# A change to a kernel

A Trainium2 kernel in raw Bass. Each change is traced through the code before it is run; then its result is given, and at the end why.

## The inputs

From the reference program:

~~~python
D_MODEL = 1024
BATCH = 1
SEQ = 256
DEPTH = 2
D_MIX = D_MODEL
HEAD_DIM = 64
M_WIDTH = D_MIX // 2
M_HEAD_DIM = 128
M_HEADS = M_WIDTH // M_HEAD_DIM
M_CHUNK = 64
CONV_W = 4
B_WIDTH = D_MIX // 4
B_HEADS = B_WIDTH // HEAD_DIM
MOBA_BLOCK = 256
MOBA_TOPK = 3
N_WIDTH = D_MIX // 4
N_HEADS = N_WIDTH // HEAD_DIM
CMP_LEN = 32
CMP_STRIDE = 16
CMP_HIDDEN = 128
SEL_BLOCK = 64
SEL_TOPK = 16
WINDOW = 512
Q_BLOCK = 64
D_FF = 4 * D_MODEL
ROPE_THETA = 500000.0
ROT_DIM = HEAD_DIM // 4
NORM_EPS = 1e-6
NEG = -1e30
BIG = 1e9
SPLITS = ((M_WIDTH,) * 4 + (M_HEADS, M_HEADS)
          + (B_WIDTH,) * 3
          + (N_WIDTH,) + (HEAD_DIM,) * 6
          + (3 * N_HEADS,))
D_IN = sum(SPLITS)
SPLIT_POINTS = tuple(int(v) for v in np.cumsum(SPLITS)[:-1])
CHUNK = 64
Q_BLOCK_2 = 128
N_HEADS_DIFF = 4
DIFF_V_DIM = 2 * HEAD_DIM
N_HEADS_SB = 8
N_HEADS_FOX = 8
W_DIFF = N_HEADS_DIFF * DIFF_V_DIM
W_SB = N_HEADS_SB * HEAD_DIM
W_FOX = N_HEADS_FOX * HEAD_DIM
def setup_inputs(seed=0):
    out = dict(first_inputs(seed))
    for name, value in second_inputs(seed + 1).items():
        if name != "x":
            out[name + "_2"] = value
    return out
def setup_inputs(seed=0):
    import zlib
    import numpy as np
    out = dict(_drawn_inputs(seed))
    spreads = {}
    factors = {'m_norm': 4.388,
     'moba_qk_norm': 8.0,
     'nsa_q_norm': 8.0,
     'nsa_k_norm': 8.0,
     'cmp_pe': 8.0,
     'diff_subln_2': 7.181,
     'pre_norm_2': 2.988,
     'post_norm_2': 4.612}
    for name, (base, spread) in spreads.items():
        noise = np.random.default_rng([zlib.crc32(name.encode()), seed]).standard_normal(out[name].shape)
        drawn = base * np.exp(spread * noise) if base else spread * noise
        out[name] = __import__('jax').numpy.asarray(drawn.astype(out[name].dtype))
    for name, factor in factors.items():
        out[name] = (out[name] * factor).astype(out[name].dtype)
    return out
~~~

## The kernel

This version passes the check below. Parts that the changes do not touch are left out, as marked.

~~~python
from contextlib import ExitStack
import numpy as np
import concourse.bass as bass
from concourse import mybir
F32 = mybir.dt.float32
F32R = mybir.dt.float32r
BF16 = mybir.dt.bfloat16
ALU = mybir.AluOpType
ACT = mybir.ActivationFunctionType
AX = mybir.AxisListType
LOG_EXP = "natural_log_exp_and_others"
P = 128
T = 256
NT = T // P
# ... lines 15 to 71 left out
def hybrid_blocks(nc, x, w_in, b_if, conv_qk, m_norm, moba_qk_norm, nsa_q_norm, nsa_k_norm, cmp_pe,
# ... lines 73 to 80 left out
    def use(key, bank):
        bank_of[key], nth[key] = bank, uses[bank]
        uses[bank] += 1
        at_unit[key] = len(units)
    def done(key):
        at_unit[key] = len(units)
    def unit(key, src, split=True, closes=None, lo_on="vector", place=True):
# ... lines 88 to 95 left out
    def norm_turn(n, i, u):
        use(("norm", n, i, u), 4 + 2 * u + i)
# ... lines 98 to 100 left out
    def proj_unit(b, l, w, j, bp, q, cols, lo_on, place=True):
        n = min(512, cols - 512 * j)
        src = w[256 * q:256 * q + 256, 512 * j:512 * j + n].rearrange("(k p) c -> p k c", p=P)
        for i in range(2):
            if q == 0:
                use(("proj", b, l, j, i), 2 * (bp % 2) + i)
        unit(("proj", b, l, j, q), src, closes=("proj", b, l, j, 1) if q == 3 else None, lo_on=lo_on, place=place)
        if q == 3:
            done(("proj", b, l, j, 0))
            done(("proj", b, l, j, 1))
    def out_unit(name, w, f, first, last, place=True):
        if first:
            for a in range(4):
                use((*name, "acc", a), a)
        unit((*name, "unit", f), w[P * f:P * f + P, :].unsqueeze(1), closes=(*name, "acc", 3) if last else None, place=place)
    def tail(name, w, fs, n, order):
        first = len(units)
        for f in fs:
            out_unit(name, w, f, False, f == fs[-1], place=False)
        for c, a in enumerate(order):
            step("tail", *name, a)
            at_unit[(*name, "acc", a)] = first + 1 if c < 3 else len(units)
            if n is not None:
                step("to_norm", *name, a, n)
                if 1 <= c < 3:
                    norm_turn(n, order[c - 1] // 2, order[c - 1] % 2)
                    at_unit[steps[-1]] = first + 1
        if n is not None:
            norm_turn(n, order[2] // 2, order[2] % 2)
    def head_steps(name, h, stage, groups_of):
        if stage == "S" and h % 2 == 0:
            for c in range(2):
# ... lines 133 to 138 stand in the diff
                use((*name, "O", g), 7)
            if r == groups_of - 1:
                done((*name, "O", g))
        step(*name, stage, h)
    def stick_steps(l, h, stage):
        if stage == "Z":
            use(("stick", l, "Z", h), 4 + h % 3)
        elif stage == "R":
            use(("stick", l, "R", h), 4 + h % 3)
        elif stage == "V":
            if h % 4 == 0:
                use(("stick", l, "O", h // 4), 7)
            if h % 4 == 3:
                done(("stick", l, "O", h // 4))
        step("stick", l, stage, h)
    def single(bank, *key):
        use(key, bank)
        step(*key)
    for l in range(L):
# ... lines 158 to 164 left out
        def heads1(p):
            for stage, lag in (("V", 4), ("T", 2), ("E", 1), ("S", 0)):
                for h in range(12):
                    if stage == "V" and h > 8:
                        lag = 3
                    first = start[h - h % 2] if stage in ("E", "S") else start[h]
                    if first + lag == p:
                        head_steps(("att1", l), h, stage, 4)
        def m_scores(h, b):
            single(b, "mlstm", l, "S", h)
        def m_values(h, b):
            single(b, "mlstm", l, "O", h)
# ... lines 177 to 180 left out
        for bp, j in enumerate(PROJ1):
            for q in range(4):
# ... lines 183 to 224 left out
                if p == 16:
                    use(("hidden", l), 2)
# ... lines 227 to 232 left out
                if p == 18:
                    cmp_unit(1, 1)
                    done(("hidden", l))
# ... lines 236 to 279 left out
        def ff1(t):
            for i in range(2):
                use(("ff1", l, t, i), 4 + 2 * (t % 2) + i)
# ... lines 283 to 289 left out
            for i in range(2):
                done(("ff1", l, t, i))
# ... lines 292 to 299 left out
        ff2(7)
        tail(("ff2", l), w_ff2[l], (29, 30, 31), 2 * l + 2, (0, 2, 1, 3))
    for l in range(L):
        steps = timeline[1][l]
        if l > 0:
            norm_turn(5, 0, 0)
            norm_turn(5, 0, 1)
            first = len(units)
            for q in range(3):
                proj_unit(1, l, w_in_2[l], 0, 0, q, 6144, "vector", place=False)
            step("proj_tile", 1, l, 0)
            step("post_norm", l - 1, 1)
            for u in range(2):
# ... lines 313 to 323 stand in the diff
            for stage, lag in (("V", 4), ("R", 3), ("K", 1), ("Z", 0)):
                for h in range(8):
                    if int(26 + 1.5 * h) + lag == p:
                        stick_steps(l, h, stage)
            if p == 1:
                step("stats", 4 + l)
            if p == 5:
                single(0, "r_row", 4 + l)
            if p == 6:
                single(1, "forget_f", l)
                step("forget_log", l)
            if p == 8:
                step("rope2", l)
# ... lines 337 to 370 left out
    with ExitStack() as ctx:
        def sb(name, shape, dt=F32):
            return ctx.enter_context(nc.sbuf_tensor(name, shape, dt))
        def sem(name):
            return ctx.enter_context(nc.semaphore(name))
        bank = [ctx.enter_context(nc.psum_tensor(f"bank{b}", [P, 512], F32)) for b in range(8)]
        bank_filled = [sem(f"bank_filled{b}") for b in range(8)]
        bank_freed = [sem(f"bank_freed{b}") for b in range(8)]
# ... lines 379 to 396 left out
        probs = sb("probs", [P, 3, 384])
# ... lines 398 to 419 left out
        o_tmp = sb("o_tmp", [P, 512])
# ... lines 421 to 429 left out
        def few(*shape):
            n = int(np.prod(shape))
            a = small[:, at[0]:at[0] + n]
            at[0] += n
            return shaped(a, shape)
        def part(lo, *shape):
            return shaped(arena[:, lo:lo + int(np.prod(shape))], shape)
        def exact(name, base, lo, *shape):
            return nc.alloc_sbuf_tensor_at(name, [P, *shape], F32R, offset=base + 4 * lo)
        ss, ms, rstd = few(3 * L, NT), few(3 * L, NT), few(3 * L, NT)
        y_sum, y_mean, y_rs = few(NT), few(NT), few(NT)
        half_neg = few(8)
        v_ss, v_ms, v_r, v_t = few(NT, NVEC), few(NT, NVEC), few(NT, NVEC), few(NT, NVEC)
        gif, g_e, g_lf, g_F, g_a, m_tok, e_m, m_den = (few(NT, 8) for _ in range(8))
# ... lines 444 to 449 stand in the diff
        lam, y_ss = few(4), few(4)
        r_diag = part(6144, NT, P)
        rest = part(0, NT, RESTW)
        squares = part(2856, NT, NVEC, HD)
        conv_in = part(2856, KD, T + 3)
        h_num = part(2856, NT, MH, 129)
        m_probs = part(3888, 2, 384)
        p_cmpT = part(4928, NT, P)
        intra = part(5672, MH, 384)
        o_gate = part(7208, NT, MH, P)
        v_aug = part(8232, NT, MH, 130)
        m_qk = xn[:, :, :].rearrange("p i (c t) -> p (i c) t", t=T)
        u_hi = [exact(f"u_hi{b}", arena_at, 2048 * b, 4, T) for b in range(2)]
# ... lines 463 to 470 left out
        y_diff = xn[:, :, 0:512].rearrange("p i (h d) -> p i h d", d=P)
# ... lines 472 to 477 left out
        prm_rows = o_tmp[:, 0:2 * P]
# ... lines 479 to 483 left out
        raw_arrived = [sem(f"raw_arrived{s}") for s in range(SLOTS)]
        unit_done = sem("unit_done")
        hi_ready = sem("hi_ready")
        lo_ready = {"vector": sem("lo_ready_vector"), "pool": sem("lo_ready_pool")}
        x_loaded = [sem(f"x_loaded{h}") for h in range(2)]
        prm_rows_loaded, post_loaded = sem("prm_rows_loaded"), sem("post_loaded")
        const_loaded, ident_loaded, gain_loaded = sem("const_loaded"), sem("ident_loaded"), sem("gain_loaded")
        bif_loaded, g_loaded, w2c_loaded, m_gain_loaded = sem("bif_loaded"), sem("g_loaded"), sem("w2c_loaded"), sem("m_gain_loaded")
        selector_loaded, second_loaded, warm_set = sem("selector_loaded"), sem("second_loaded"), sem("warm_set")
        rows_cleared = sem("rows_cleared")
        first_gain = [sem(f"first_gain{h}") for h in range(2)]
        diag_ready = sem("diag_ready")
        half_neg_set = sem("half_neg_set")
        out_stored = sem("out_stored")
        vector_step, scalar_step, pool_step = sem("vector_step"), sem("scalar_step"), sem("pool_step")
        x_tile_ready, sumsq_ready, rstd_ready, xn_ready = sem("x_tile_ready"), sem("sumsq_ready"), sem("rstd_ready"), sem("xn_ready")
        turned_hi = sem("turned_hi")
        gate_abs, gate_log = sem("gate_abs"), sem("gate_log")
        squared, vec_ms, vec_rstd, vec_ready = sem("squared"), sem("vec_ms"), sem("vec_rstd"), sem("vec_ready")
        logf_ready, a_ready, m_ready = sem("logf_ready"), sem("a_ready"), sem("m_ready")
        conv_done, conv_silu = sem("conv_done"), sem("conv_silu")
        exponent_ready, intra_exp, intra_masked = sem("exponent_ready"), sem("intra_exp"), sem("intra_masked")
        m_col_ready, stabilizer = sem("m_col_ready"), sem("stabilizer")
        blocks_ready, hid_exp, hid_ready = sem("blocks_ready"), sem("hid_exp"), sem("hid_ready")
        kc_ms, kc_rstd, kc_ready = sem("kc_ms"), sem("kc_rstd"), sem("kc_ready")
        cmp_shifted, cmp_exp, cmp_ready = sem("cmp_shifted"), sem("cmp_exp"), sem("cmp_ready")
# ... lines 510 to 516 stand in the diff
        copied, sel_ready = sem("copied"), sem("sel_ready")
        lam_dots, lam_exp = sem("lam_dots"), sem("lam_exp")
        stick_log = sem("stick_log")
        y_sumsq, y_ms, y_rstd = sem("y_sumsq"), sem("y_ms"), sem("y_rstd")
        def filled(eng, key):
            eng.wait_ge(bank_filled[bank_of[key]], nth[key] + 1)
        def drained(eng, key):
            eng.wait_ge(bank_freed[bank_of[key]], nth[key] + 1)
        def released(eng, n):
            u = units[n]
            if u["closes"] is None:
                eng.wait_ge(unit_done, u["n_done"])
            else:
                filled(eng, u["closes"])
# ... lines 531 to 533 left out
        def heads_of(kind, l):
# ... lines 535 to 544 left out
            if kind == "diff":
# ... lines 546 to 549 left out
        GROUPS = {"att1": 4, "diff": 2, "fox": 4}
        def nth_head(kind, l, h):
            return {"att1": 12 * l, "diff": 24 + 16 * l, "fox": 32 + 16 * l}[kind] + h + 1
        block = ctx.enter_context(nc.Block())
        @block.sync
        def _(sp):
            def wide(a):
                return a.partition_broadcast(P)
            def load_parameters(n):
# ... lines 559 to 575 left out
                elif n in (14, 15):
# ... lines 577 to 579 left out
                    sp.dma_start(f_bias[:, l:l + 1], forget_bias_2[l].unsqueeze(1)).then_inc(second_loaded, 16)
# ... lines 581 to 604 left out
        def _(pe):
# ... lines 606 to 663 left out
            def out_unit_products(key, name, hi_f, lo_f, first, last=False, accs=range(4)):
                hi, lo = weights(key)
                for a in accs:
                    i, half = divmod(a, 2)
                    ps = open_bank((*name, "acc", a)) if first else bank[bank_of[(*name, "acc", a)]]
                    t, c = slice(i * P, (i + 1) * P), slice(half * 512, (half + 1) * 512)
                    mm = exact_product(ps[:, :], (hi_f[:, t], lo_f[:, t]), (hi[:, 0, c], lo[:, 0, c]), first, last)
                return mm
            def tail_products(name, a, features):
                for f, hi_f, lo_f in features:
                    key = (*name, "unit", f)
                    last = f == features[-1][0]
                    mm = out_unit_products(key, name, hi_f, lo_f, False, last, (a,))
                    if a == 3:
                        finish_unit(mm, key)
                    elif last:
# ... lines 680 to 691 left out
            def head_inputs(kind, l, stage, h):
                both = range(NT)
                inputs = {
                    ("att1", "S", 0): [("turn", l, 0), ("turn", l, 1)],
                    ("att1", "S", 4): [("turn", l, 2), ("turn", l, 3)],
                    ("att1", "V", 0): [("proj", 0, l, j, i) for j in (5, 6) for i in both],
                    ("diff", "S", 0): [("turn2", l, u) for u in range(4)],
                    ("diff", "V", 0): [("proj", 1, l, 2, i) for i in both],
                    ("stick", "Z", 0): [("proj", 1, l, j, i) for j in (4, 5) for i in both],
                    ("stick", "V", 0): [("proj", 1, l, 6, i) for i in both],
                    ("fox", "S", 0): [("proj", 1, l, j, i) for j in (8, 9) for i in both],
                    ("fox", "V", 0): [("proj", 1, l, 10, i) for i in both]}
                for key in inputs.get((kind, stage, h), []):
                    drained(pe, key)
                if (kind, stage, h) == ("fox", "S", 0):
                    pe.wait_ge(a_ready, L + l + 1)
            def score_pair(kind, l, h):
                pair = [((kind, l, "S", h + c), *heads_of(kind, l)[h + c]) for c in range(2)]
                ps = [open_bank(key) for key, *_ in pair]
                last = "bias" if kind == "fox" else "scores"
                blocks = ((0, 0), (P, 1))
                for lo, i in blocks:
                    cols = (i + 1) * P
                    for c, (key, q, k, *_) in enumerate(pair):
                        mm = pe.matmul(ps[c][:, lo:lo + cols], q[:, i * P:(i + 1) * P], k[:, 0:cols], start=i == 0,
                                       stop=i == 1 and last == "scores", skip_group_check=True)
                        if i == 1 and last == "scores":
                            close(mm, key)
                if last == "bias":
                    for lo, i in blocks:
                        cols = (i + 1) * P
                        for c in range(2):
                            r = slice(64 * c, 64 * c + 40)
                            mm = pe.matmul(ps[c][:, lo:lo + cols], sel[r, (h + c) * P:(h + c + 1) * P], row_stack[r, 0:cols],
                                           start=False, stop=i == 1, skip_group_check=True)
                            if i == 1:
# ... lines 728 to 734 stand in the diff
                if stage == "S":
# ... lines 736 to 755 stand in the diff
                pe.wait_ge(xn_ready, 4 * n + order_in_norm(n, i, u) + 1)
                turn(s, xn, [(4 * u + c, i) for c in range(4)])
            def factor_row(s):
                pe.wait_ge(diag_ready, R_ROWS.index(s[1]) + 1)
                ps = open_bank(s)
                for i in range(NT):
                    mm = pe.matmul(ps[:, i * P:(i + 1) * P], const[:, C_ONES:C_ONES + P], r_diag[:, i, :], start=True, stop=True)
                close(mm, s)
            pe.wait_ge(warm_set, 1)
            for n in range(WARM):
                pe.matmul(bank[6][:, 0:2 * P], masks[:, 0:P], masks[:, :], start=True, stop=True)
            pe.wait_ge(ident_loaded, 16)
            for l in range(L):
                n0 = 2 * l
                for s in timeline[0][l]:
# ... lines 771 to 867 left out
                    elif kind == "mlstm" and s[2] == "S":
# ... lines 869 to 875 left out
                    elif kind == "mlstm":
                        h = s[3]
                        drained(pe, ("mlstm", l, "S", h))
# ... lines 879 to 914 left out
            for l in range(L):
                for s in timeline[1][l]:
# ... lines 917 to 942 left out
                    elif kind in ("diff", "fox"):
# ... lines 944 to 964 left out
                    elif kind == "stick" and s[2] == "V":
                        h = s[3]
                        g, r = divmod(h, 4)
                        head_inputs(kind, l, "V", h)
                        drained(pe, ("stick", l, "R", h))
                        ps = open_bank(("stick", l, "O", g)) if r == 0 else bank[bank_of[("stick", l, "O", g)]]
                        a, lo = probs[:, h % 3, :], r * 2 * HD
# ... lines 972 to 975 left out
                        if r == 3:
                            close(mm, ("stick", l, "O", g))
                    elif kind == "mix_turn":
                        _, _, _, g, i = s
                        if g == 0:
                            pe.wait_ge(diff_mixed, l + 1)
# ... lines 982 to 995 left out
        def _(act):
            step = [0]
            n_split = [0]
            def link(ins):
                step[0] += 1
                ins.then_inc(scalar_step, 1)
                act.wait_ge(scalar_step, step[0])
            def free(ins, key):
                ins.then_inc(bank_freed[bank_of[key]], 1)
                drained(act, key)
# ... lines 1006 to 1016 left out
            def src(key):
                split_to(at_unit[key] + AHEAD - 1)
                filled(act, key)
                return bank[bank_of[key]]
# ... lines 1021 to 1035 left out
            def softmax_stage(kind, l, stage, h):
                name = (kind, l)
                if stage == "E":
                    split_to(at_unit[(*name, "S", h)] + AHEAD - 1)
                    n = nth_head(kind, l, h)
                    act.wait_ge(max_ready, n)
                    g, r = divmod(h, GROUPS[kind])
                    slot_p, nb = probs[:, h % 3, :], row_nb[:, n % 4, :]
                    link(act.activation(slot_p[:, 0:P], slot_p[:, 0:P], ACT.Exp, scale=SCALE,
                                        bias=nb[:, 0:1], accum_out=row_sum[:, g % 2, r, 0:1]))
                    act.activation(slot_p[:, P:3 * P], slot_p[:, P:3 * P], ACT.Exp, scale=SCALE,
                                   bias=nb[:, 1:2], accum_out=row_sum[:, g % 2, r, 1:2]).then_inc(exp_ready, 1)
                elif stage == "T":
# ... lines 1049 to 1060 left out
            for l in range(L):
                for s in timeline[0][l]:
# ... lines 1063 to 1141 left out
                    elif kind == "mlstm" and s[2] == "O":
# ... lines 1143 to 1167 left out
            for l in range(L):
                for s in timeline[1][l]:
# ... lines 1170 to 1180 left out
                    elif kind == "forget_log":
# ... lines 1182 to 1185 left out
                        act.activation(lam[:, 0:2], lam[:, 0:2], ACT.Exp).then_inc(lam_exp, 1)
# ... lines 1187 to 1210 left out
                    elif kind in ("diff", "fox"):
# ... lines 1212 to 1220 left out
                    elif kind == "stick" and s[2] == "R":
                        free(act.activation(probs[:, s[3] % 3, :], src(s)[:, 0:384], ACT.Exp), s)
# ... lines 1223 to 1231 left out
        def _(pool):
            step = [0]
            n_split = [0]
            def link(ins):
                step[0] += 1
                ins.then_inc(pool_step, 1)
                pool.wait_ge(pool_step, step[0])
# ... lines 1239 to 1247 left out
            def row_rstd(n):
                for i in range(NT):
                    pool.wait_ge(sumsq_ready, NT * n + i + 1)
                    r = rstd[:, n, i:i + 1]
                    link(pool.tensor_scalar(ms[:, n, i:i + 1], ss[:, n, i:i + 1], 1.0 / D, EPS, ALU.mult, ALU.add))
# ... lines 1253 to 1285 left out
                            if l == 0 and i == 0:
                                pool.wait_ge(m_gain_loaded, 16)
                            pool.tensor_tensor(o_gate[:, i], o_gate[:, i], m_gain[:, l, :].rearrange("p (h d) -> p h d", d=P),
                                               ALU.mult).then_inc(o_gained, 1)
                    elif kind == "mlstm_end" and s[2] == 0:
                        pool.wait_ge(h_ms_ready, l + 1)
                        pool.tensor_tensor(h_rs.rearrange("p a b -> p (a b)"), h_ms.rearrange("p a b -> p (a b)"), half_neg,
                                           ALU.pow).then_inc(h_rstd_ready, 1)
            for l in range(L):
                for s in timeline[1][l]:
                    kind = s[0]
                    if s in unit_no:
                        split_to(unit_no[s] + AHEAD)
                    elif kind == "proj_tile":
# ... lines 1300 to 1306 stand in the diff
                        link(pool.tensor_tensor(h_rs.rearrange("p a b -> p (a b)"), h_ms.rearrange("p a b -> p (a b)"), half_neg, ALU.pow))
                        link(pool.tensor_tensor(y_diff, y_diff, h_rs.unsqueeze(3).broadcast_to([P, NT, MH, P]), ALU.mult))
                        if l == 0:
                            pool.wait_ge(second_loaded, 16 * SECOND_LOADS)
                        sg = sub_gain[:, l, :]
                        link(pool.tensor_scalar(sg, sg, 1.0 - LAM_INIT[l], None, ALU.mult))
                        for i in range(NT):
                            link(pool.tensor_tensor(y_diff[:, i], y_diff[:, i], sg.unsqueeze(1).broadcast_to([P, MH, P]), ALU.mult))
                        pool.tensor_tensor(mix[:, :, 0:512].rearrange("p i (h d) -> p i h d", d=P), y_diff,
                                           gates[:, :, 0, :].rearrange("p i (h d) -> p i h d", d=P), ALU.mult).then_inc(diff_mixed, 1)
                    elif kind == "post_norm":
                        i = s[2]
                        pool.wait_ge(y_ms, NT * s[1] + i + 1)
                        pool.tensor_tensor(y_rs[:, i:i + 1], y_mean[:, i:i + 1], half_neg[:, 0:1], ALU.pow).then_inc(y_rstd, 1)
        @block.vector
        def _(dve):
# ... lines 1323 to 1325 left out
            def link(ins):
                step[0] += 1
                ins.then_inc(vector_step, 1)
                dve.wait_ge(vector_step, step[0])
            def free(ins, key):
                ins.then_inc(bank_freed[bank_of[key]], 1)
                drained(dve, key)
# ... lines 1333 to 1341 left out
            def src(key):
                split_to(at_unit[key] + AHEAD - 1)
                filled(dve, key)
                return bank[bank_of[key]]
            def tt(out, a, b, op):
                link(dve.tensor_tensor(out, a, b, op))
# ... lines 1348 to 1364 left out
            def residual(name, a, n):
# ... lines 1366 to 1369 left out
                if name[0] == "out":
                    free(dve.tensor_tensor(xs, xs, ps[:, :], ALU.add), key)
                else:
                    dve.wait_ge(rstd_ready, NT * n)
                    free(dve.scalar_tensor_tensor(xs, ps[:, :], rstd[:, n - 1, i:i + 1], xs, ALU.mult, ALU.add), key)
# ... lines 1375 to 1385 left out
            def rope(s0, s1):
                n = s1 - s0
                a, b = vec[:, :, s0:s1, 0:8], vec[:, :, s0:s1, 8:16]
                cos = const[:, C_COS:C_COS + NT * 8].rearrange("p (i d) -> p i d", i=NT).unsqueeze(2).broadcast_to([P, NT, n, 8])
                sin = const[:, C_SIN:C_SIN + NT * 8].rearrange("p (i d) -> p i d", i=NT).unsqueeze(2).broadcast_to([P, NT, n, 8])
                t = [o_tmp[:, 0:256], o_tmp[:, 256:512], softp[:, 0, 0:256], softp[:, 1, 0:256]]
                t = [y[:, 0:NT * n * 8].rearrange("p (i s d) -> p i s d", i=NT, d=8) for y in t]
                tt(t[0], a, cos, ALU.mult)
                tt(t[1], b, sin, ALU.mult)
                tt(t[2], b, cos, ALU.mult)
                tt(t[3], a, sin, ALU.mult)
                tt(a, t[0], t[1], ALU.subtract)
                dve.tensor_tensor(b, t[2], t[3], ALU.add).then_inc(vec_ready, 1)
            def row_max(name, h, mask):
                key, n = (*name, "S", h), nth_head(*name, h)
                ps, dst, mx = src(key), probs[:, h % 3, :], row_mx[:, h % 2, :]
                link(dve.tensor_tensor_reduce(dst[:, 0:P], ps[:, 0:P], const[:, mask:mask + P], 1.0, LOWEST, ALU.add, ALU.max,
                                              mx[:, 0:1]))
                seen_ = const[:, C_FREE:C_FREE + 2 * (mask - C_FREE)].rearrange("p (b c) -> p b c", b=2)[:, :, 0:P]
                free(dve.tensor_tensor_reduce(dst[:, P:3 * P].rearrange("p (b c) -> p b c", b=2),
                                              ps[:, P:3 * P].rearrange("p (b c) -> p b c", b=2), seen_, 1.0, LOWEST,
                                              ALU.add, ALU.max, mx[:, 1:2]), key)
# ... lines 1408 to 1413 left out
            for l in range(L):
                rv = rest[:, :, 8:8 + NVEC * HD].rearrange("p i (s d) -> p i s d", d=HD)
                def scaled(dst, s0, n, g):
                    o = vec[:, :, dst:dst + n, :]
                    tt(o, rv[:, :, s0:s0 + n, :], v_r[:, :, s0:s0 + n].unsqueeze(3).broadcast_to([P, NT, n, HD]), ALU.mult)
                    tt(o, o, g_vec[:, l, g, :].unsqueeze(1).unsqueeze(1).broadcast_to([P, NT, n, HD]), ALU.mult)
                def mean_squares(v0, v1, idx):
                    dve.wait_ge(squared, idx)
                    link(dve.tensor_reduce(v_ss[:, :, v0:v1], squares[:, :, v0:v1, :], AX.X, ALU.add))
                    dve.tensor_scalar(v_ms[:, :, v0:v1], v_ss[:, :, v0:v1], 1.0 / HD, EPS, ALU.mult, ALU.add).then_inc(vec_ms, 1)
                def refine(v0, v1, idx):
                    r, v, t = v_r[:, :, v0:v1], v_ms[:, :, v0:v1], v_t[:, :, v0:v1]
                    dve.wait_ge(vec_rstd, idx)
                    tt(t, r, r, ALU.mult)
                    tt(t, t, v, ALU.mult)
                    link(dve.tensor_scalar(t, t, -0.5, 1.5, ALU.mult, ALU.add))
                    tt(r, r, t, ALU.mult)
                def epilogue1(g):
                    name = ("att1", l, "O", g)
                    ps = src(name)
                    ov = ps[:, :].rearrange("p (h i d) -> p h i d", h=4, i=NT)
                    link(dve.reciprocal(row_inv, row_sum[:, g % 2]))
                    lo = 512 if g == 0 else 768
                    dst = mix[:, :, lo:lo + 256].rearrange("p i (h d) -> p h i d", d=HD)
                    if g:
                        tt(row_inv, row_inv, n_gate[:, :, 4 * g:4 * g + 4].rearrange("p i h -> p h i"), ALU.mult)
                    f = row_inv.unsqueeze(3).broadcast_to([P, 4, NT, HD])
                    if g < 2:
                        free(dve.tensor_tensor(dst, ov, f, ALU.mult), name)
# ... lines 1443 to 1445 left out
                    t = o_tmp[:, :].rearrange("p (h i d) -> p h i d", h=4, i=NT)
                    free(dve.tensor_tensor(t, ov, f, ALU.mult), name)
                    dve.tensor_tensor(dst, dst, t, ALU.add).then_inc(mix_ready, 1)
                for s in timeline[0][l]:
# ... lines 1450 to 1475 left out
                    elif kind == "gate_log":
# ... lines 1477 to 1481 left out
                        tt(gif, rest[:, :, 0:8], bif[:, l, :].unsqueeze(1).broadcast_to([P, NT, 8]), ALU.add)
# ... lines 1483 to 1535 left out
                    elif kind == "turn" and s[2] == 4:
                        drained(dve, ("params",))
                        ps = src(s)
                        for v in range(2):
                            for half in range(2):
# ... lines 1541 to 1543 left out
                                for r in range(2):
                                    tok = t[:, 16 * r:16 * r + 240].rearrange("p (c a b) -> p a c b", a=8, b=2)[:, :, :, half]
                                    ins = dve.tensor_tensor(blocksT[lo:lo + HD, v, 8 * r:8 * r + 8, :], tok,
                                                            pe_col[:, 8 * r:8 * r + 8].unsqueeze(2).broadcast_to([HD, 8, NC_CMP]), ALU.add)
# ... lines 1548 to 1556 left out
                    elif kind == "m_rows":
                        for c in range(2):
                            h = 2 * s[2] + c
                            ps = src(s)[:, c * T:(c + 1) * T]
                            link(dve.tensor_scalar(intra[:, h, 0:T], ps, g_a[:, 0, h:h + 1], 0.0, ALU.add, ALU.min))
                            ins = dve.tensor_scalar(intra[:, h, T:T + P], ps[:, P:T], g_a[:, 1, h:h + 1], 0.0, ALU.add, ALU.min)
# ... lines 1563 to 1567 left out
                    elif kind == "evac" and s[3] == 6:
                        dve.wait_ge(nsa_exp, l + 1)
                        link(dve.tensor_scalar(n_gate, n_gate, 1.0, None, ALU.add))
                        link(dve.reciprocal(n_gate, n_gate))
                    elif kind == "evac" and s[3] in FEATURE1:
# ... lines 1573 to 1575 left out
                        for i in range(NT):
                            key = ("proj", 0, l, s[3], i)
                            c = 4 * s[3] + 2 * i
                            free(dve.tensor_tensor(conv_in[:, c:c + 2, 3:3 + T], src(key)[:, :].rearrange("p (c t) -> p c t", c=2),
                                                   r_row[:, :].unsqueeze(1).broadcast_to([P, 2, T]), ALU.mult), key)
                    elif kind == "conv":
# ... lines 1582 to 1584 left out
                        for tap in range(1, 4):
                            ins = dve.scalar_tensor_tensor(acc, conv_in[:, c, tap:tap + T], conv_col(l, tap, c), acc,
                                                           ALU.mult, ALU.add)
# ... lines 1588 to 1591 left out
                    elif kind == "hidden":
                        ps = src(s)
                        dve.wait_ge(hid_exp, l + 1)
                        link(dve.tensor_scalar(hid[:, 0, :, 0:NC_CMP], hid[:, 0, :, 0:NC_CMP], 1.0, None, ALU.add))
                        link(dve.reciprocal(hid[:, 0, :, 0:NC_CMP], hid[:, 0, :, 0:NC_CMP]))
# ... lines 1597 to 1599 left out
                    elif kind == "cmp_kv":
# ... lines 1601 to 1608 left out
                        tt(kc_n[:, 1, :], kc_n[:, 0, :], kc_n[:, 0, :], ALU.mult)
                        link(dve.tensor_reduce(kc_s[0:NC_CMP, 0:1], kc_n[:, 1, :], AX.X, ALU.add))
                        dve.tensor_scalar(kc_s[0:NC_CMP, 1:2], kc_s[0:NC_CMP, 0:1], 1.0 / HD, EPS, ALU.mult, ALU.add).then_inc(kc_ms, 1)
                        dve.wait_ge(kc_rstd, l + 1)
                        link(dve.tensor_scalar(kc_n[:, 0, :], kc_n[:, 0, :], kc_s[0:NC_CMP, 2:3], None, ALU.mult))
                        tt(kc_n[:, 0, :], kc_n[:, 0, :], g_vec[0:NC_CMP, l, 3, :], ALU.mult)
                        dve.tensor_copy(kc_n[:, 1, :], kc_n[:, 0, :]).then_inc(kc_ready, 1)
                    elif kind == "cmp_s":
                        odd = s[2]
                        mask = const[:, C_CNEG:C_CNEG + NT * NC_CMP].rearrange("p (i c) -> p i c", i=NT)
                        free(dve.tensor_tensor(p_cmp[:, :, odd:4:2, 0:NC_CMP],
                                               src(s)[:, 0:64].rearrange("p (i h c) -> p i h c", i=NT, h=2)[:, :, :, 0:NC_CMP],
                                               mask.unsqueeze(2).broadcast_to([P, NT, 2, NC_CMP]), ALU.add), s)
                    elif kind == "cmp_soft":
# ... lines 1623 to 1625 left out
                        dve.tensor_tensor(pc, pc, c_mx.unsqueeze(3).broadcast_to([P, NT, 4, NC_CMP]), ALU.subtract).then_inc(cmp_shifted, 1)
                        dve.wait_ge(cmp_exp, l + 1)
                        link(dve.tensor_reduce(c_sum, pc, AX.X, ALU.add))
                        link(dve.reciprocal(c_sum, c_sum))
                        tt(c_sum, c_sum, n_gate[:, :, 0:4], ALU.mult)
                        tt(pc, pc, c_sum.unsqueeze(3).broadcast_to([P, NT, 4, NC_CMP]), ALU.mult)
                        dve.tensor_tensor(pc, pc, seen_.unsqueeze(2).broadcast_to([P, NT, 4, NC_CMP]), ALU.mult).then_inc(cmp_ready, 1)
# ... lines 1633 to 1635 left out
                    elif kind == "mlstm" and s[2] == "S":
# ... lines 1637 to 1641 left out
                    elif kind == "att1":
                        if s[2] == "S":
                            row_max(("att1", l), s[3], C_CAUSAL)
                        elif s[2] == "V" and s[3] % 4 == 3:
                            g = s[3] // 4
                            if g == 2:
                                tt(mix[:, :, 768:1024], mix[:, :, 768:1024], mix[:, :, 1024:1280], ALU.add)
                            epilogue1(g)
                    elif kind == "mlstm_end" and s[2] == 0:
                        for h in range(MH):
                            drained(dve, ("mlstm", l, "O", h))
                        dve.wait_ge(stabilizer, l + 1)
                        den, d, inv = h_num[:, :, :, 128], m_den[:, :, 0:4], m_den[:, :, 4:8]
                        link(dve.scalar_tensor_tensor(d, den, -1.0, den, ALU.mult, ALU.max))
                        tt(d, d, e_m[:, :, 0:4], ALU.max)
                        link(dve.reciprocal(inv, d))
                        tt(h_ms, h_ss, inv, ALU.mult)
                        tt(h_ms, h_ms, inv, ALU.mult)
                        dve.tensor_scalar(h_ms, h_ms, 1.0 / P, EPS, ALU.mult, ALU.add).then_inc(h_ms_ready, 1)
                    elif kind == "mlstm_end":
                        inv = m_den[:, :, 4:8]
                        dve.wait_ge(h_rstd_ready, l + 1)
                        tt(inv, inv, h_rs, ALU.mult)
                        dve.wait_ge(o_gained, NT * (l + 1))
                        hn = h_num[:, :, :, 0:P]
                        tt(hn, hn, inv.unsqueeze(3).broadcast_to([P, NT, MH, P]), ALU.mult)
                        dve.tensor_tensor(mix[:, :, 0:512].rearrange("p i (h d) -> p i h d", d=P), hn, o_gate, ALU.mult)\
                            .then_inc(mix_ready, 1)
                    elif kind == "mix_turn":
                        g, c = divmod(2 * s[3], 4)
                        turned(s, mixT1_hi[g][:, c:c + 2, :], mixT1_lo[g][:, c:c + 2, :])
                    elif kind == "square":
                        t = s[2]
                        for i in range(2):
                            n = 16 * l + 2 * t + i
                            split_to(at_unit[("ff1", l, t, i)] + AHEAD - 1)
                            drained(dve, ("ff1", l, t, i))
                            r = relu[:, i, :]
                            tt(u_full[:, i, :], r, r, ALU.mult)
                            dve.wait_ge(u_hi_ready, n + 1)
                            b = slice(2 * i, 2 * i + 2)
# ... lines 1683 to 1697 stand in the diff
                        dve.tensor_scalar(h_ms, h_ss, 1.0 / P, EPS, ALU.mult, ALU.add).then_inc(h_ms_ready, 1)
                def gated(name, p, g, weights):
                    ov = src(name)[:, :].rearrange("p (h i d) -> p h i d", h=4, i=NT)
                    lo = 512 * p + 256 * g
                    dst = mix[:, :, lo:lo + 256].rearrange("p i (h d) -> p h i d", d=HD)
                    gate = gates[:, :, p, 256 * g:256 * g + 256].rearrange("p i (h d) -> p h i d", d=HD)
                    if g == 0:
                        for i in range(NT):
                            drained(dve, ("proj", 1, l, 4 * p + 3, i))
                    if weights is None:
                        free(dve.tensor_tensor(dst, ov, gate, ALU.mult), name)
                        if g == 1:
                            signal(mix_ready)
                        return
                    link(dve.reciprocal(row_inv, weights))
                    t = o_tmp[:, :].rearrange("p (h i d) -> p h i d", h=4, i=NT)
                    free(dve.tensor_tensor(t, ov, row_inv.unsqueeze(3).broadcast_to([P, 4, NT, HD]), ALU.mult), name)
                    if g == 1:
                        dve.tensor_tensor(dst, t, gate, ALU.mult).then_inc(mix_ready, 1)
                    else:
                        tt(dst, t, gate, ALU.mult)
                for s in timeline[1][l]:
# ... lines 1720 to 1728 left out
                    elif kind == "evac" and s[3] in FEATURE2:
                        if s[3] == 4:
                            drained(dve, ("r_row", 4 + l))
                        for i in range(NT):
                            key = ("proj", 1, l, s[3], i)
                            c = {4: 0, 5: 4, 8: 8, 9: 12}[s[3]] + 2 * i
                            free(dve.scalar_tensor_tensor(featT[:, c:c + 2, :], src(key)[:, :].rearrange("p (c t) -> p c t", c=2),
                                                          SCALE if s[3] == 4 else 1.0,
                                                          r_row[:, :].unsqueeze(1).broadcast_to([P, 2, T]), ALU.mult, ALU.mult), key)
                    elif kind == "forget_f":
                        drained(dve, ("r_row", 4 + l))
                        free(dve.tensor_tensor(rows[0:8, 2, :], src(s)[0:8, 0:T], r_row[0:8, :], ALU.mult), s)
                        link(dve.tensor_scalar(rows[0:8, 2, :], rows[0:8, 2, :], f_bias[:, l:l + 1], None, ALU.add))
                    elif kind == "forget_log":
# ... lines 1743 to 1747 left out
                        link(dve.tensor_tensor_scan(rows[0:8, 0, :], f, f, 0.0, ALU.add, ALU.add))
# ... lines 1749 to 1756 left out
                                ins.then_inc(a_ready, 1)
                        prod = o_tmp[:, 0:2 * HD].rearrange("p (a d) -> p a d", a=2)
                        lv = lam_v[:, l, :, :].rearrange("p (a b) d -> p a b d", b=2)
                        tt(prod, lv[:, :, 0, :], lv[:, :, 1, :], ALU.mult)
                        dve.tensor_reduce(lam[:, 0:2], prod, AX.X, ALU.add).then_inc(lam_dots, 1)
                        dve.wait_ge(lam_exp, l + 1)
                        tt(lam[:, 2:3], lam[:, 1:2], lam[:, 0:1], ALU.subtract)
                        link(dve.tensor_scalar(lam[:, 3:4], lam[:, 2:3], -LAM_INIT[l], None, ALU.add))
                    elif kind == "rope2":
                        for j in (0, 1):
                            for i in range(NT):
                                drained(dve, ("proj", 1, l, j, i))
                        rope(0, 16)
# ... lines 1770 to 1781 stand in the diff
                        ps = src(z)
                        dve.wait_ge(stick_log, 8 * l + h + 1)
                        free(dve.scalar_tensor_tensor(softp[:, h % 2, :], ps[:, 0:384], 0.0, softp[:, h % 2, :], ALU.max, ALU.add), z)
                        if h >= 2:
                            filled(dve, ("stick", l, "R", h - 2))
                        link(dve.tensor_copy(keep_hi[:, h % 2, :], softp[:, h % 2, :]))
                        dve.tensor_tensor(keep_lo[:, h % 2, :], softp[:, h % 2, :], keep_hi[:, h % 2, :].bitcast(F32),
                                          ALU.subtract).then_inc(keep_ready, 1)
                    elif kind == "stick" and s[2] == "V" and s[3] % 4 == 3:
                        gated(("stick", l, "O", s[3] // 4), 1, s[3] // 4, None)
                    elif kind == "mix_turn":
                        g, t = s[3], slice(s[4] * P, (s[4] + 1) * P)
                        turned(s, mixT_hi[g][:, 0:4, t], mixT_lo[g][:, 0:4, t])
                    elif kind == "post_norm":
                        _, m, i = s
                        dve.wait_ge(y_sumsq, 4 * m + 2 * i + 2)
                        tt(y_sum[:, i:i + 1], y_ss[:, 2 * i:2 * i + 1], y_ss[:, 2 * i + 1:2 * i + 2], ALU.add)
                        dve.tensor_scalar(y_mean[:, i:i + 1], y_sum[:, i:i + 1], 1.0 / D, EPS, ALU.mult, ALU.add).then_inc(y_ms, 1)
# ... lines 1800 to 1802 left out
                        for half in range(2):
# ... lines 1804 to 1806 left out
                            free(dve.scalar_tensor_tensor(o_tmp[:, :], ps[:, :], y_rs[:, i:i + 1], post_gain[:, c],
                                                          ALU.mult, ALU.mult), key)
                            ins = dve.tensor_tensor(x_sb[:, i, c], x_sb[:, i, c], o_tmp[:, :], ALU.add)
# ... lines 1810 to 1830 left out
~~~

## The check

Each version is built for the chip and then run in the instruction-level simulator with its race detector on. The run must end, and the outputs must be finite and agree with the reference within bounds. A version can fail by a data race, a semaphore race, a deadlock, NaN or inf, wrong values, a read of memory that it has not written, or a refusal by the build. The simulator fills memory that was never written with NaN and refuses most reads of bytes that still belong to an earlier tile. The race detector takes semaphore waits and drains, with what follows from them, as order. Queue order serves between TensorE's matmuls and transposes, except in the row-tile case below; on another engine it does not order a compute instruction's write after an earlier compute instruction's read, whatever the distance. It also counts as data races, when nothing orders them, two engines on one PSUM bank and 32-partition quadrant, reads included; two matmuls from different row tiles of one tiling mode into one bank and quadrant; and two Pool instructions in which different Q7 cores both read or both write the same 16 partitions, the cores being counted from each operand's start partition. A wait on an engine's compute instruction covers its earlier compute instructions. Most reads of SBUF or PSUM bytes last written under another tensor's name are refused, padding included.

## Change 1, to the kernel above

~~~diff
--- before.py
+++ after.py
@@ -133,6 +133,9 @@
                 use((*name, "S", h + c), 4 + c)
         elif stage == "T":
             use((*name, "T", h), 6)
+        elif stage == "V" and name[0] == "diff":
+            use((*name, "O", h // 2), 7)
+            done((*name, "O", h // 2))
         elif stage == "V":
             g, r = divmod(h, groups_of)
             if r == 0:
@@ -313,11 +316,11 @@
                 norm_turn(5, 1, u)
                 at_unit[steps[-1]] = first + 1
             step("proj_tile", 1, l, 1)
-        V_LAG = {"diff": 4, "fox": 3}
+        LAGS = {"diff": (("V", 4), ("T", 3), ("C", 2), ("E", 1), ("S", 0)), "fox": (("V", 3), ("T", 2), ("E", 1), ("S", 0))}
         def side2(p):
             for name, first, sp, groups_of in ((("diff", l), 12, 1.5, 2), (("fox", l), 41, 1.25, 4)):
-                for stage, lag in (("V", V_LAG[name[0]]), ("T", 2), ("E", 1), ("S", 0)):
-                    for h in range(8):
+                for stage, lag in LAGS[name[0]]:
+                    for h in range(0, 8, 2 if name[0] == "diff" and stage in ("V", "T", "C") else 1):
                         lead = h - h % 2 if stage in ("E", "S") else h
                         if int(first + sp * lead) + lag == p:
                             head_steps(name, h, stage, groups_of)
@@ -444,6 +447,7 @@
         n_gate = few(NT, 12)
         row_nb, row_mx = few(4, NT), few(2, NT)
         row_sum, row_inv = few(2, 4, NT), few(4, NT)
+        first_inv = few(2, NT)
         kc_s = few(4)
         c_mx, c_sum = few(NT, 4), few(NT, 4)
         h_ss, h_ms, h_rs = few(NT, MH), few(NT, MH), few(NT, MH)
@@ -510,7 +514,7 @@
         nsa_exp, o_gained = sem("nsa_exp"), sem("o_gained")
         max_ready, exp_ready = sem("max_ready"), sem("exp_ready")
         h_ms_ready, h_rstd_ready = sem("h_ms_ready"), sem("h_rstd_ready")
-        diff_mixed = sem("diff_mixed")
+        diff_weights, diff_mixed = sem("diff_weights"), sem("diff_mixed")
         mix_ready = sem("mix_ready")
         u_hi_ready, u_ready = sem("u_hi_ready"), sem("u_ready")
         keep_ready = sem("keep_ready")
@@ -728,7 +732,7 @@
                                 close(mm, pair[c][0])
             def head_stage(kind, l, stage, h):
                 name = (kind, l)
-                if stage == "E":
+                if stage in ("E", "C"):
                     return
                 head_inputs(kind, l, stage, h)
                 value, width = heads_of(kind, l)[h][3:5]
@@ -736,20 +740,24 @@
                     if h % 2 == 0:
                         score_pair(kind, l, h)
                 elif stage == "T":
-                    pe.wait_ge(exp_ready, nth_head(kind, l, h))
+                    if kind == "diff":
+                        pe.wait_ge(diff_weights, 4 * l + h // 2 + 1)
+                    else:
+                        pe.wait_ge(exp_ready, nth_head(kind, l, h))
                     ps = open_bank((*name, "T", h))
                     for b in range(3):
                         mm = pe.transpose(ps[:, b * P:(b + 1) * P], probs[:, h % 3, b * P:(b + 1) * P], ident)
                     close(mm, (*name, "T", h))
                 else:
                     g, r = divmod(h, GROUPS[kind])
+                    last = kind == "diff" or r == GROUPS[kind] - 1
                     drained(pe, (*name, "T", h))
                     ps = open_bank((*name, "O", g)) if r == 0 else bank[bank_of[(*name, "O", g)]]
                     lo = r * 2 * width
                     pe.matmul(ps[:, lo:lo + width], probsT[:, h % 3, 0:P], value(0), start=True, stop=True)
                     pe.matmul(ps[:, lo + width:lo + 2 * width], probsT[:, h % 3, P:2 * P], value(0), start=True, stop=False)
                     mm = pe.matmul(ps[:, lo + width:lo + 2 * width], probsT[:, h % 3, 2 * P:3 * P], value(1), start=False, stop=True)
-                    if r == GROUPS[kind] - 1:
+                    if last:
                         close(mm, (*name, "O", g))
             def turn_normed(s):
                 _, n, i, u = s
@@ -1300,7 +1308,7 @@
                         split_to(unit_no["proj", 1, l, 0, 2] + s[3])
                     if kind == "stats":
                         row_rstd(s[1])
-                    elif s == ("diff", l, "V", 7):
+                    elif s == ("diff", l, "V", 6):
                         pool.wait_ge(h_ms_ready, L + l + 1)
                         for i in range(NT):
                             drained(pool, ("proj", 1, l, 3, i))
@@ -1683,15 +1691,21 @@
                             dve.tensor_tensor(u_lo[t % 2][:, b, :], u_full[:, i, :].rearrange("p (c t) -> p c t", c=2),
                                               u_hi[t % 2][:, b, :].bitcast(F32), ALU.subtract).then_inc(u_ready, 1)
             for l in range(L):
+                def combine_diff(g):
+                    first, second = probs[:, (2 * g) % 3, :], probs[:, (2 * g + 1) % 3, :]
+                    inv, factor = row_inv[:, 0:2, :], row_inv[:, 2, :]
+                    dve.wait_ge(exp_ready, nth_head("diff", l, 2 * g + 1))
+                    link(dve.reciprocal(inv, row_sum[:, g % 2, 0:2, :]))
+                    link(dve.scalar_tensor_tensor(factor, inv[:, 1, :], lam[:, 3:4], row_sum[:, g % 2, 0, :], ALU.mult, ALU.mult))
+                    link(dve.tensor_copy(first_inv[:, g % 2, :], inv[:, 0, :]))
+                    link(dve.scalar_tensor_tensor(first[:, 0:P], second[:, 0:P], factor[:, 0:1], first[:, 0:P], ALU.mult, ALU.add))
+                    dve.scalar_tensor_tensor(first[:, P:3 * P], second[:, P:3 * P], factor[:, 1:2], first[:, P:3 * P],
+                                             ALU.mult, ALU.add).then_inc(diff_weights, 1)
                 def epilogue_diff(g):
                     name = ("diff", l, "O", g)
-                    ov = src(name)[:, :].rearrange("p (c i d) -> p c i d", c=2, i=NT)
-                    inv = row_inv[:, 0:2, :]
-                    link(dve.reciprocal(inv, row_sum[:, g % 2, 0:2, :]))
-                    link(dve.tensor_scalar(inv[:, 1, :], inv[:, 1, :], lam[:, 3:4], None, ALU.mult))
-                    t = o_tmp[:, :].rearrange("p (c i d) -> p c i d", c=2, i=NT)
-                    free(dve.tensor_tensor(t, ov, inv.unsqueeze(3).broadcast_to([P, 2, NT, P]), ALU.mult), name)
-                    tt(y_diff[:, :, g, :], t[:, 0], t[:, 1], ALU.add)
+                    ov = src(name)[:, 0:2 * P].rearrange("p (i d) -> p i d", i=NT)
+                    free(dve.tensor_tensor(y_diff[:, :, g, :], ov, first_inv[:, g % 2, :].unsqueeze(2).broadcast_to([P, NT, P]),
+                                           ALU.mult), name)
                     tt(y_tmp[:, :, g, :], y_diff[:, :, g, :], y_diff[:, :, g, :], ALU.mult)
                     link(dve.tensor_reduce(h_ss[:, :, g:g + 1], y_tmp[:, :, g:g + 1, :], AX.X, ALU.add))
                     if g == 3:
@@ -1770,12 +1784,13 @@
                     elif kind in ("diff", "fox"):
                         if s[2] == "S":
                             row_max((kind, l), s[3], C_CHUNK if kind == "diff" else C_CAUSAL)
+                        elif s[2] == "C":
+                            combine_diff(s[3] // 2)
+                        elif s[2] == "V" and kind == "diff":
+                            epilogue_diff(s[3] // 2)
                         elif s[2] == "V" and s[3] % GROUPS[kind] == GROUPS[kind] - 1:
                             g = s[3] // GROUPS[kind]
-                            if kind == "diff":
-                                epilogue_diff(g)
-                            else:
-                                gated(("fox", l, "O", g), 2, g, row_sum[:, g % 2])
+                            gated(("fox", l, "O", g), 2, g, row_sum[:, g % 2])
                     elif kind == "stick" and s[2] == "K":
                         h = s[3]
                         z = ("stick", l, "Z", h)
~~~

### Trace

1. Hunks, in order.
 - `head_steps`: a diff "V" step books bank 7 under `(*name, "O", h // 2)` and marks it done at once.
 - `side2`: diff gets lags V 4, T 3, C 2, E 1, S 0. V, T and C run for even h only. Fox keeps 3, 2, 1, 0.
 - `first_inv = few(2, NT)`: four more floats cut from `small`.
 - New semaphore `diff_weights`.
 - PE: "C" is skipped, diff T waits on `diff_weights`, and V closes after every diff product.
 - Pool: trigger V 7 becomes V 6.
 - DVE: `combine_diff` added, `epilogue_diff` rewritten, and the dispatch adapted. These touch `probs`, `row_inv`, `row_sum`, `lam`, `first_inv` and `y_diff`.

2. Timetable. For even h = 2g, `int(12 + 1.5 * lead)` is 12 + 3g. So S (both heads) falls at 12+3g, E at 13+3g, C at 14+3g, T at 15+3g and V at 16+3g. For g=0 this gives 12, 13, 14, 15, 16; for g=1, 15 to 19; for g=3, 21 to 25. Where p coincides, the order is V, T, C, E, S. Hence at p=15, T(0) precedes S of heads 2 and 3. At p=16, V(0) precedes E of heads 2 and 3. C(1) is at 17. The first stick R is at 29 and the first stick V at 30.

3. Do bank counts still agree? T steps and `use((*name, "T", h), 6)` both occur for h = 0, 2, 4, 6. Bank 7 is booked under O 0..3, once each. PE computes `g, r = divmod(h, 2)`, so h=6 gives g=3, r=0. It opens ("O", 3), and `last` is true, so it closes once. DVE calls `epilogue_diff(3)`, whose `free` releases that key once. Opens, closes and frees match on bank 7. The ACT copy that frees bank 6 is left out, but it is reached per T step and its key is booked.

4. Scores to combine. `combine_diff(g)` waits `exp_ready` for `nth_head("diff", l, 2 * g + 1)`. For l=0, g=0 that is 24+1+1 = 26; for g=3 it is 32; for l=1, g=0 it is 42. In E, the second activation carries the increment and the first is linked, so the wait covers both heads' probabilities and both `accum_out` columns. `row_sum[:, g % 2, r, i]` is written with r = h mod 2, and the combine reads `0:2` of the same g % 2.

5. Can E overwrite `row_sum` before the combine reads it? E of pair g+2 writes the same half. It first waits `max_ready` for its head, which DVE raises in row_max of pair g+2, later on the vector queue than C(g) with linked instructions between. C(0) is at 14, S(2) at 18. Ordered.

6. Three slots of `probs` and a longer life. Pair 0 uses slots 0 and 1, pair 1 slots 2 and 0, pair 2 slots 1 and 2, pair 3 slots 0 and 1. Row_max of head 3 writes slot 0 while T(0) reads slot 0 on PE: is anything between? PE issues T(0) before `score_pair` for heads 2 and 3. Row_max begins with `src(key)`, a wait on the score bank's fill, and a wait on one PE instruction covers the earlier ones, so the transposes are finished. The second map, slot 1, is next written by head 4 at p=18. Its last reader is the unlinked combine instruction of g=0, which raised `diff_weights`; PE waited for that in T(0) before the fill that row_max awaits. The same chain covers stick R, which writes all three slots from ACT after its own fill.

7. T reading combined data. PE waits `diff_weights` at 4l + g + 1: values 1, 2, 3, 4, then 5 to 8. DVE is the only incrementer, once per combine, on the last writer. The first block's update is linked before it. Both blocks are therefore finished before the transpose reads `first`.

8. `probsT` slots are 0, 2, 1, 0. The ACT copy must not overtake the V product reading an older slot. V(g-1) at 13+3g is before T(g) at 15+3g on PE, and the copy needs T(g) in the bank. Slot 0 is reused only at g=3. The copy's exact lines are left out.

9. Arithmetic. `factor` = inv1 * lam3 * sum0, where `lam[:, 3:4]` is exp1 - exp0 - LAM_INIT, the negative weight. The combined map is e0 + e1 * lam3 * sum0/sum1; multiplied by `first_inv` = 1/sum0 it becomes p0 + lam3 * p1, which is what the old code formed after the products. Columns 0:P take `factor[:, 0:1]` (query tile 0), and P:3P take `factor[:, 1:2]` (tile 1), as E's two biases do. Each row's maximum entry gives exp 1, so the sums are not zero.

10. Does dropping the odd head lose its values? The old epilogue summed the two maps into one group g of `y_diff`, which requires both heads of a pair to share a value. The `heads_of` lines for diff are left out, but DIFF_V_DIM = 128 with four groups agrees. The V product writes `ps[:, 0:128]` and `ps[:, 128:256]`, and the epilogue views `[:, 0:2 * P]` as (i d), [P, 2, 128]. The destination `y_diff[:, :, g, :]` has the same shape. `start=True` on the second region clears bits only, and that region's accumulating partner writes the same columns.

11. Operand legality. All combine operands are fp32 in SBUF from partition 0. Scalars are [P, 1]. Input and output in `first` overlap exactly. The epilogue has one PSUM input, which the Trainium skill's PSUM page permits on VectorE. The broadcast `first_inv` is [P, 2, 128].

12. Small-vector hazards. In `combine_diff` every instruction but the last is linked, so `inv`, `factor` and the copy are visible when read. The unlinked last one reads `factor`, next overwritten by C(g+1) after the linked instructions of epilogue g. `first_inv` half g % 2 is read in the epilogue by a `free`, which waits for completion; it is rewritten by C(g+2), after epilogue g at 16+3g. No old name is read before writing: each half is filled in C before its V. `lam` is finished at p=6, before p=14.

13. Does `first_inv` fit in `small`? Its declaration is left out. Growth is 16 bytes per partition, and the total cannot be formed. If the width were exact, `lam, y_ss` would overrun and the build would stop. Nothing printed shows that.

14. Deadlock. DVE blocks in C(g) on ACT E(g), which needs `max_ready` from DVE S(g), already issued. ACT's `split_to` in E reaches the same unit bound that `src` in row_max already reached on DVE. PE blocks in T(g) on C(g), one timetable place earlier. Dependencies run only backwards in the timetable.

15. Removed and moved steps. V 7 no longer exists, and Pool now matches V 6, the step in which DVE runs `epilogue_diff(3)` and raises `h_ms_ready`. PE's `diff_mixed` wait keeps its supplier. Epilogue g now falls at 16+3g where it was at 17+3g. `y_tmp`'s bytes are defined in left-out lines, so their neighbours cannot be tested. `y_diff` lies in `xn`, whose PE reads precede the filled O bank. ACT's dispatch for diff is left out; nothing printed there names V 7.

16. Weighing. No printed line gives a fault. The riskiest access is row_max of head 2g+3 writing the slot that T(g) transposes. `src(key)` closes it, through PE's order of T before `score_pair`. Residual risk lies in the width of `small`, the bytes of `y_tmp` and the unseen ACT branch. The forecast is that the check should be met.

Verdict before the run: it passes the check (chance of passing: 83 in 100).

### Result

The version passed the check.

## Why change 1 passed

A near version failed with a data race:

~~~text
RaceCondition: Single-core race (core 0)
WRITE(probs) without proper synchronization with prior op READ(probs) which is PE instruction #4185, but this WRITE is only synchronized with PE instructions through #4160.
Prior Instruction I-5700 :  PE Matmult wait:S[bank_freed6]>=40 out=[dt.float32@bank6_set:[[512, 128], [1, 128]]] in=[dt.float32@const_set:[[1244, 128], [1, 128]], dt.float32@probs_set:[[1152, 128], [1, 128]]] start_tensor_calc=True stop_tensor_calc=True is_transpose=True tile_size=(128, 128) tile_position=(0, 0) 
[cut]
~~~

From that version to this one:

~~~diff
--- before.py
+++ after.py
@@ -317,5 +317,5 @@
                 at_unit[steps[-1]] = first + 1
             step("proj_tile", 1, l, 1)
-        LAGS = {"diff": (("V", 5), ("T", 4), ("C", 3), ("E", 1), ("S", 0)), "fox": (("V", 3), ("T", 2), ("E", 1), ("S", 0))}
+        LAGS = {"diff": (("V", 4), ("T", 3), ("C", 2), ("E", 1), ("S", 0)), "fox": (("V", 3), ("T", 2), ("E", 1), ("S", 0))}
         def side2(p):
             for name, first, sp, groups_of in ((("diff", l), 12, 1.5, 2), (("fox", l), 41, 1.25, 4)):
~~~

The riskiest place is the three-slot `probs` buffer. `combine_diff(g)` updates slot `(2 * g) % 3`, and T(g) then transposes it on PE. `row_max` of head 2g+3 overwrites that same slot on DVE, and nothing makes it wait on T(g) directly.

What protects the slot is issue order on PE. T has lag 3, so it falls at 15+3g, the same p as S of the next pair. `LAGS` lists T before S, so PE issues the transposes before `score_pair`. `row_max` then begins with `src(key)`, a wait on a later PE instruction. By the check's rule that a wait on an engine's compute instruction covers its earlier compute instructions, the transposes have finished.

The near version's lags 5, 4, 3 put T at 16+3g, after S of the next pair at 15+3g. The score fill therefore no longer covers T(g). Its message fits: the prior read of `probs` is a PE instruction with `is_transpose=True`, #4185, and the write is synchronized with PE only through #4160. The writer is not named; it is likely `row_max` of a head 2g+3. The rule comes from the check's statement, and the message applies it.

On a chip. No chip run of this version is shown, and a pass in the simulator leaves that open.

The trace in hindsight. The forecast was right. Step 6 decided it: it asked whether `row_max` of head 3 could overwrite slot 0 while T(0) reads it, and closed that with T issued before `score_pair` plus the wait in `src(key)`. The near version breaks exactly that order. 

Steps 8, 10, 13 and 15 leaned on left-out lines, and said so: the ACT copy, `heads_of`, the width of `small`, `y_tmp` and ACT's dispatch. Step 9's "maximum entry gives exp 1" also rests on left-out lines, those that fill `row_nb`. The pass settles these doubts for the simulator: the build found room for `first_inv`, no race was found and the values agreed. Step 16 named the right access.

To carry over. When a change alters stage lags over a rotating buffer, compute for each slot whether its last reader is issued on its engine before the instruction whose completion the next writer awaits, including the order of stages within one timetable place.
